# A change to a kernel

A Trainium2 kernel in raw Bass. Each change is traced through the code before it is run; then its result is given, and at the end why.

## The inputs

From the reference program:

~~~python
D_MODEL = 1024
BATCH = 1
SEQ = 512
DEPTH = 1
GRID_W = 64
CTX_LEN = 256
RET_HEADS = 8
RET_QK_DIM = 64
RET_V_DIM = 128
RET_QK_WIDTH = RET_HEADS * RET_QK_DIM
RET_V_WIDTH = RET_HEADS * RET_V_DIM
CHUNK = 128
ROPE_BASE = 10000.0
FOURIER_GROUPS = 4
FOURIER_GROUP_DIM = 128
FOURIER_WIDTH = FOURIER_GROUPS * FOURIER_GROUP_DIM
Q_OFF = 0
K_OFF = Q_OFF + RET_QK_WIDTH
V_OFF = K_OFF + RET_QK_WIDTH
G_OFF = V_OFF + RET_V_WIDTH
F_OFF = G_OFF + RET_V_WIDTH
IN_COLS = F_OFF + FOURIER_WIDTH
N_BRANCHES = 2
FFN_DIM = 2816
CONV_W = 3
N_MOD = 6
EPS = 1e-6
A_GROUPS = 8
A_WIDTH = 1024
A_GROUP_DIM = A_WIDTH // A_GROUPS
N_HEADS = 16
N_KV_HEADS = 4
HEAD_DIM = 64
B_WIDTH = N_HEADS * HEAD_DIM
KV_WIDTH = N_KV_HEADS * HEAD_DIM
WINDOW = 128
BLOCK = 128
N_EXPERTS = 16
CAPACITY_FACTOR = 2
D_EXPERT = 2048
OFF_U = 0
OFF_VA = OFF_U + A_WIDTH
OFF_Q = OFF_VA + A_WIDTH
OFF_K = OFF_Q + B_WIDTH
OFF_VB = OFF_K + KV_WIDTH
OFF_GATE = OFF_VB + KV_WIDTH
_drawn_inputs = setup_inputs
def setup_inputs(seed=0):
    out = dict(first_inputs(seed))
    for name, value in second_inputs(seed + 1).items():
        if name != "x":
            out[name + "_2"] = value
    return out
def setup_inputs(seed=0):
    import zlib
    import numpy as np
    out = dict(_drawn_inputs(seed))
    spreads = {}
    factors = {'b_mod': 4.787,
     'norm1_w': 4.223,
     'b_branch_gate': 8.0,
     'norm2_w': 3.28,
     'conv_b': 8.0,
     'ctx_2': 8.0,
     'c_ctx_2': 6.144,
     'b_ada_2': 5.752,
     'norm1_g_2': 8.0,
     'b_merge_gate_2': 8.0,
     'gmlp_ln_g_2': 8.0,
     'gmlp_ln_b_2': 8.0,
     'b_spatial_2': 8.0,
     'attn_sink_2': 8.0,
     'w_proj_b_2': 3.289,
     'norm2_g_2': 8.0}
    for name, (base, spread) in spreads.items():
        noise = np.random.default_rng([zlib.crc32(name.encode()), seed]).standard_normal(out[name].shape)
        drawn = base * np.exp(spread * noise) if base else spread * noise
        out[name] = __import__('jax').numpy.asarray(drawn.astype(out[name].dtype))
    for name, factor in factors.items():
        out[name] = (out[name] * factor).astype(out[name].dtype)
    return out
~~~

## The kernel

This version passes the check below. Parts that the changes do not touch are left out, as marked.

~~~python
from contextlib import ExitStack
import numpy as np
import concourse.bass as bass
from concourse import mybir
F32 = mybir.dt.float32
F32R = mybir.dt.float32r
ALU = mybir.AluOpType
ACT = mybir.ActivationFunctionType
AX = mybir.AxisListType
P = 128
D = 1024
KT = D // P
L = 512
# ... lines 14 to 27 left out
FG = 4
# ... lines 29 to 41 left out
CONST = {}
# ... lines 43 to 53 left out
def masked(n):
    return [(0, 0)] * (n > 0) + [(min(n, 1) + 1, 1)] * (n < TT - 1)
ACT_TURNS = 3
PE_MODS = 4
# ... lines 58 to 64 stand in the diff
    return sum(min(window(j)[4], ACT_TURNS) if by == "A" else max(window(j)[4] - ACT_TURNS, 0)
               for j in range(i))
class Banks:
    def __init__(self):
        self.tiles, self.where, self.units = [], {}, []
    def add(self, name, by, width=1):
        if width == 2 and len(self.units) % 2:
            self.units.append(None)
        i = len(self.tiles)
        assert name not in self.where, name
        nth = sum(1 for t in self.tiles if t[1] == by) + 1
        self.tiles.append((name, by, len(self.units), nth, width))
        self.where[name] = i
        self.units += [i] * width
    def skip(self, n):
        self.units += [None] * n
# ... lines 81 to 92 left out
def plan_banks():
# ... lines 94 to 104 left out
    for c in range(PE_MODS):
        b.add(("mod1", c), "A")
        b.add(("mod1", "T", c), "D")
        if c in (1, 2):
            b.skip(6)
# ... lines 110 to 115 left out
    b.skip(1)
# ... lines 117 to 137 left out
                b.add(("var", j - 1, g), "A")
    b.skip(2)
    for n in range(KT):
        b.add(("g", n), "A")
# ... lines 142 to 149 stand in the diff
    for n in range(KT):
        b.add(("out1", n), "D")
    norm("n2")
    for j in range(UPN):
# ... lines 154 to 185 left out
    b.skip(4)
    b.add(("vc2", 1), "A")
    b.skip(4)
# ... lines 189 to 204 left out
def build_two_blocks(nc, x, c, ctx, w_mod, w_in, ret_decay_f, ret_decay_b, w_ret_out, w_four_out,
# ... lines 206 to 208 left out
                     consts, rope, dft_len, dft_dim, dist, vectors, ctx_t, w_mod_rows, out):
    banks = plan_banks()
    es = ExitStack()
    with es:
# ... lines 213 to 231 left out
        ps = es.enter_context(nc.psum_tensor("ps", [P, 8 * 512], F32))
# ... lines 233 to 237 left out
        def at(off, *dims, rounded=False):
            n = int(np.prod(dims))
            assert off + n <= AW, (off, n)
            v = (arena_r if rounded else arena)[:, off:off + n]
            if len(dims) == 2:
                v = v.rearrange("p (a b) -> p a b", a=dims[0])
            if len(dims) == 3:
                v = v.rearrange("p (a b c) -> p a b c", a=dims[0], b=dims[1])
            if len(dims) == 4:
                v = v.rearrange("p (a b c d) -> p a b c d", a=dims[0], b=dims[1], c=dims[2])
            return v
        def slot(i, k):
            return slots[i % SLOTS][:, :].rearrange("p (k n) -> p k n", k=k)
        names = """landed0 landed1 landed2 landed3 landed4 landed5 landed6 landed7 chunk_free tile_full freed_a freed_d consts_in
            vecs_in half_low x_squared_odd ctx_in ctx_t_in first_mods bcast_in dve_chain pool_chain ones_ready silu_ready mods_ready high_ready low_ready
            loads_turn merged_high merged_low branch_high branch_low act_high act_low h_plain
            h_rounded h4_ready sq_ready sum_ready quarter_high final_ready root_ready ctx_squared x_squared g_quarter recip_ready scaled h_ready rope_cos rope_in q_ready kw_ready
            decay_ready qdec_ready dist_in table_in table_arg table_exp table_ready o_square g_ready
            merged_ready pair_in0 pair_in1 pair_in2 pair_in3 up_halves_in conv_mid gelu_ready act_ready ln_ready ln_stats ln_root ya_ready exp_done
# ... lines 257 to 263 stand in the diff
        def tile(name):
            w = banks.tiles[banks.where[name]][4]
            k = banks.bank(name)
            return ps[:, k * 512:k * 512 + 512 * w]
        filled = []
        def claim(pe, name):
            for by, count in banks.before(name):
                pe.wait_ge(FREED[by], count)
            return tile(name)
        def fill(name, last):
            assert banks.where[name] == len(filled), name
            filled.append(name)
            last.then_inc(S["tile_full"], 1)
        def wait_full(eng, name):
            eng.wait_ge(S["tile_full"], banks.where[name] + 1)
            return tile(name)
        evacuated = {"A": 0, "D": 0}
        def free(name, by, last):
            _, b, _, nth, _ = banks.tiles[banks.where[name]]
            evacuated[by] += 1
            assert b == by and nth == evacuated[by], name
            if last is None:
                nc.vector.sem_inc(FREED[by], 1)
            else:
                last.then_inc(FREED[by], 1)
        def wait_freed(eng, name):
            _, by, _, nth, _ = banks.tiles[banks.where[name]]
            eng.wait_ge(FREED[by], nth)
# ... lines 292 to 398 left out
        def wait_spent(sp, n):
            if order[n] in ROW_MODS:
                sp.wait_ge(S["mod_summed"], summed_mods(*order[n]))
            elif order[n] in last_tile:
                sp.wait_ge(S["tile_full"], banks.where[last_tile[order[n]]] + 1)
# ... lines 404 to 409 left out
        branches = {"m1": ((11264, FG), (0, KT)), "m2": ((0, KT), (4096, KT))}
# ... lines 411 to 415 left out
        SUM_TO = {2: 6, 3: 4, 4: 6, 6: 6}
# ... lines 417 to 460 left out
        rinvs = [[at(13440 + 512 * (2 * j + g), L) for g in range(2)] for j in range(2)]
        rinvs += [rinvs[0], [at(17792, L), at(10880, L)]]
        band = at(18304, P)
# ... lines 464 to 473 stand in the diff
        def branch_high(tag, p, k):
            return first_highs[tag][:, k, :] if p == 0 and k < 4 else (h_high, h_low)[p][:, k, :]
        act_highs = [at(14336, 4, L, rounded=True), h_high, h_low, at(11264, 2, L, rounded=True)]
# ... lines 477 to 552 left out
        def _(sp):
# ... lines 554 to 583 left out
            sp.wait_ge(S["tile_full"], banks.where["m2", "proj", "b", 1, 3] + 1)
# ... lines 585 to 595 left out
            for j in range(STEPS):
                for r in range(2):
                    if (j, r) == (STEPS - 1, 1):
                        continue
                    if r == 0:
                        sp.wait_ge(S["half_free"], 2 * j + 2)
# ... lines 602 to 619 left out
            for t in range(TT - 1):
                sp.wait_ge(S["out_ready"], 2 * t + 2)
                sp.dma_start(out[0, t * P:(t + 1) * P, :], out_sb[:, t, :]).then_inc(S["stored"], 16)
            for hh in range(2):
                sp.wait_ge(S["out_ready"], 2 * TT - 1 + hh)
                sp.dma_start(out[0, L - P:L, hh * 512:(hh + 1) * 512],
                             out_sb[:, TT - 1, hh * 512:(hh + 1) * 512]).then_inc(S["stored"], 16)
            sp.wait_ge(S["stored"], 16 * (TT + 1))
        @block.tensor
        def _(pe):
# ... lines 630 to 681 left out
            def norm_step(m, tag, width, k):
                first = SUM_TO.get(m, 0)
# ... lines 684 to 706 left out
            def mod_turn(tag, c):
# ... lines 708 to 712 left out
                fill((tag, "T", c), last)
            def mod_step(tag, c):
                w = slot(landed(pe, (tag, c)), KT)
                t = claim(pe, (tag, c))
# ... lines 717 to 720 left out
                fill((tag, c), last)
            def merge(tag):
                ready = 0 if tag == "m1" else FG + KT
                for i, (kind, part, nq) in enumerate(MERGE):
                    name = (tag, kind, part, nq)
                    tiles = [(*name, n) for n in range(4)]
                    if kind == "gate":
                        done = 3 if (tag, i) == ("m2", 0) else 0
                        feature_tiles(name, tiles[done:], h_parts, c0=done * P)
# ... lines 730 to 739 left out
            def route_bias_tile():
                pe.wait_ge(S["router_in"], 16)
                t = claim(pe, "rbias")
# ... lines 743 to 745 left out
                fill("rbias", last)
            def route_step(k):
                if k == 0:
                    pe.wait_ge(S["router_w"], 1)
                r = claim(pe, "router") if k == 0 else tile("router")
# ... lines 751 to 754 left out
                if k == KT - 1:
                    fill("router", last)
            def out_proj(tag, mtag, m, norm_tag):
# ... lines 758 to 762 left out
                for n in range(4, KT):
                    feature_tiles((tag, 1), [(tag, n)], x, c0=n % 4 * P,
# ... lines 765 to 786 left out
            def context_state():
                pe.wait_ge(S["kw_ready"], 4)
                wait_freed(pe, ("vc", 1, CT - 1))
                t = claim(pe, "S").rearrange("p (d j e) -> p d j e", d=2, j=4)
# ... lines 791 to 796 left out
                fill("S", last)
            def half_states():
                wait_freed(pe, ("v", 1, TT - 1))
                wait_freed(pe, ("kt", TT - 1))
                t = claim(pe, "KV").rearrange("p (d j e) -> p d j e", d=2, j=4)
# ... lines 802 to 807 left out
                fill("KV", last)
# ... lines 809 to 817 left out
            def scores(j, c):
                for g in range(2):
                    claim(pe, ("s", j, c, g))
                for i in range(2 * c, 2 * c + 2):
                    for g in range(2):
# ... lines 823 to 826 left out
                        if i % 2:
                            fill(("s", j, c, g), last)
            def weighted(j, g, start):
                t = claim(pe, ("o", j, g)) if start else tile(("o", j, g))
# ... lines 831 to 835 left out
                if not start:
                    fill(("o", j, g), last)
            def carried(j):
# ... lines 839 to 841 left out
                claim(pe, ("o", j, 1))
                for d in range(2):
                    for c in range(2):
                        src = state if c == d else half_state
                        for g in (1, 0):
# ... lines 847 to 850 left out
                            if g == 0 and d + c == 2:
                                fill(("o", j, 0), last)
            def variance(j):
                for g in range(2):
                    wait_freed(pe, ("o", j, g))
                    t = claim(pe, ("var", j, g))
                    fill(("var", j, g), pe.matmul(t, mean_ones[:, 0:P], osqs[g], start=True, stop=True))
# ... lines 858 to 868 left out
                if j:
                    variance(j - 1)
            for n in range(2):
                feature_tiles(("in1", 4 + n), [("g", 4 * n + i) for i in range(4)], h_parts)
# ... lines 873 to 891 stand in the diff
            first_tiles(("up", 0), [("up", 0, n) for n in range(4)], h_parts, "h_ready", 2 * KT)
            for j in range(1, UPN):
                feature_tiles(("up", j), [("up", j, n) for n in range(4)], h_parts)
            for j in range(6):
                kt = 4 if j < 5 else 2
                w = parts_of(("down", j), kt)
                for n in range(KT):
                    t = tile(("down", n)) if j else claim(pe, ("down", n))
# ... lines 900 to 905 left out
                    if j == 5:
                        fill(("down", n), last)
# ... lines 908 to 918 left out
            for i in range(2):
                feature_tiles(("in2", 1), [("u", 4 + i)], h_parts, c0=i * P)
            norm(4, "nf1", L, lambda: feature_tiles(("in2", 1), [("u", 6)], h_parts, c0=2 * P), 6)
            feature_tiles(("in2", 1), [("u", 7)], h_parts, c0=3 * P)
# ... lines 923 to 925 left out
            pe.wait_ge(S["stage2_in"], 16 * 4)
# ... lines 927 to 930 left out
            for cc in range(TT):
                pe.wait_ge(S["ln_ready"], cc + 1)
                for g in range(NG):
                    t = claim(pe, ("mix", g)) if cc == 0 else tile(("mix", g))
                    last = pe.matmul(t[:, cc * P:(cc + 1) * P], va[:, cc, g * P:(g + 1) * P], ws_t[:, g, :],
                                     start=True, stop=True)
                    if cc == TT - 1:
                        fill(("mix", g), last)
            feature_tiles(("in2", 4), [("q2", i) for i in range(1, 4)], h_parts, c0=P)
            feature_tiles(("in2", 5), [("q2", 4 + i) for i in range(4)], h_parts)
            feature_tiles(("in2", 6), [("k2", i) for i in range(2)], h_parts)
            token_tiles(("in2", 6), [("vb", t) for t in range(TT)], h_parts, c0=256, width=256)
            pe.wait_ge(S["h_ready"], 5 * KT)
            feature_tiles(("in2", 6), [("kc2", 1)], hc2_parts, width=LC, c0=P)
            feature_tiles(("in2", 6), [("kc2", 0)], hc2_parts, width=LC)
            token_tiles(("in2", 6), [("vc2", 0)], hc2_parts, c0=256, width=256)
# ... lines 947 to 1015 left out
            def first_gate(n):
                name = ("m2", *MERGE[0])
                feature_tiles(name, [(*name, n)], h_parts, c0=n * P)
# ... lines 1019 to 1022 left out
            for i in range(UNITS + 2):
# ... lines 1024 to 1039 left out
                if i == 0:
                    token_tiles(("in2", 6), [("vc2", 1)], hc2_parts, c0=256, width=256, t0=1)
# ... lines 1042 to 1074 left out
            pe.wait_ge(S["chosen_ready"], 1)
# ... lines 1076 to 1096 left out
            def gather(it, steps=range(STEPS)):
                pe.wait_ge(S["sel_ready"], it + 1)
                for j in steps:
                    for r in range(2):
# ... lines 1101 to 1107 left out
                        elif it == 0 and d == 1:
                            last.then_inc(S["xe_first"], 1)
            def widen(it, j, first, full):
                if it == 0 and first == 0 and j == 0:
                    pe.wait_ge(S["xe_first_kept"], 1)
# ... lines 1113 to 1118 left out
                for r in range(2):
# ... lines 1120 to 1133 left out
                    if it == 0 and first == 0 and r == 0:
                        la.then_inc(S["half_free"], 1)
                        lb.then_inc(S["half_free"], 1)
# ... lines 1137 to 1147 left out
            def weigh(it):
                b0 = weighed_at(it)
                pe.wait_ge(S["hmt_ready"], FQ * it + (FQ if b0 else 2))
                if it == 0:
                    pe.wait_ge(S["rank_masked"], 1)
# ... lines 1153 to 1165 left out
            def spread_rows(it):
                pe.wait_ge(S["x_added"], KT * it)
                for i, src in enumerate((mod_cols2[:, 40:48, 0], cols[:, 3, V1["final"]:V1["final"] + KT])):
# ... lines 1169 to 1171 left out
                    last.then_inc(S["rows_full"], 1)
# ... lines 1173 to 1180 left out
            for it in range(PAIRS):
# ... lines 1182 to 1191 left out
                if it == PAIRS - 1:
                    pe.wait_ge(S["rows_kept"], 4)
# ... lines 1194 to 1233 left out
        def _(act_e):
            A = act_e.activation
            def copy_out(name, dst, func=ACT.Copy, width=512, **kw_):
                t = wait_full(act_e, name)[:, 0:width]
                free(name, "A", A(dst, t, func, **kw_))
# ... lines 1239 to 1279 left out
            def round_h(nth, k, high, src):
                act_e.wait_ge(S["h_plain"], KT * {0: 0, 1: 1, 4: 2}[nth] + k + 1)
                A(high(k, 0, src.shape[2]), src[:, k, :], ACT.Copy).then_inc(S["h_rounded"], 1)
            issued = [0]
            def prepare(name):
                for i in next_splits(issued, name):
# ... lines 1286 to 1291 left out
                    A(slots_r[high_slot(i)][:, 0:n], slots[sl][:, 0:n], ACT.Copy).then_inc(S["high_ready"], 1)
# ... lines 1293 to 1296 left out
            def half_high(kind, i, q):
# ... lines 1298 to 1302 left out
                A(slots_r[high_slot(at_split)][:, c], slots[split[at_split] % RAW][:, c], ACT.Copy).then_inc(
# ... lines 1304 to 1313 left out
            def mod_rows(tag, c):
                if c >= 2:
                    wait_full(act_e, (tag, "T", c - 2))
                copy_out((tag, c), m_sb[:, c % 2, :])
            def rope_raw(tag, i, g, rawbuf, scale):
# ... lines 1319 to 1321 left out
                copy_out((tag, i), rawbuf[i] if g < 8 else rawbuf[:, i % 2, :], ACT.Copy, scale=scale)
            def branch_highs(tag, p, ks):
                for k in ks:
                    A(branch_high(tag, p, k), branch_views[tag][p][:, k, :], ACT.Copy).then_inc(
                        S["branch_high"], 1)
            def merge_gates(tag, vi):
                for i, (kind, part, nq) in enumerate(MERGE):
# ... lines 1329 to 1331 left out
                    if kind == "gate":
                        first = 8 if (tag == "m1") == (part == "a") else 0
                        for n in range(4):
                            if i == 3 and n == 1:
                                if tag == "m1":
                                    wait_freed(act_e, ("z", FG - 1))
# ... lines 1338 to 1341 left out
                            col = V1["b_gate"] + first + 4 * nq + n
                            copy_out((tag, "gate", part, nq, n), merge_views[tag]["ab".index(part)][:, 4 * nq + n, :],
# ... lines 1344 to 1346 left out
                    if i == 4:
                        if tag == "m1":
                            act_e.wait_ge(S["g_ready"], KT)
# ... lines 1350 to 1352 left out
                    if i == 7:
                        wait_full(act_e, (tag, "proj", "a", 1, 3))
                        for k in range(KT):
                            act_e.wait_ge(S["merged_ready"], (0 if tag == "m1" else KT) + k + 1)
                            A(h_high[:, k, :], merge_views[tag][0][:, k, :], ACT.Copy).then_inc(S["merged_high"], 1)
# ... lines 1358 to 1363 left out
            for k in range(0, KT, 2):
# ... lines 1365 to 1368 left out
                copy_out(("xT", k), xT[:, k, :])
# ... lines 1370 to 1390 left out
            A(ea, decay, ACT.Exp).then_inc(S["decay_exp"], 1)
            act_e.wait_ge(S["decay_ready"], 1)
            for d in range(2):
                for t in range(CT):
                    c0 = CONST["age"][0] + 2 * d + t
                    A(ctxw[:, d, t, :], lg[:, 8 * d:8 * d + 8], ACT.Exp, scale=cst[:, c0:c0 + 1]).then_inc(
                        S["decay_exp"], 1)
# ... lines 1398 to 1402 left out
            for t in range(CT):
                copy_out(("kc", t), kc[:, t, :])
# ... lines 1405 to 1411 left out
            def decay_table(h):
                if h >= 4:
                    wait_freed(act_e, ("s", h // 2 - 2, 1, h % 2))
                tb, c0, c1 = tables[h // 2 % 2][h % 2], P, 2 * P
                A(tb[:, 0:c0], dist_sb[:, 0:c0], ACT.Exp, scale=ea[:, 8 + h:9 + h])
                A(tb[:, c1:], dist_sb[:, c1:], ACT.Exp, scale=lg[:, h:h + 1])
                act_e.wait_ge(S["table_arg"], h + 1)
                A(tb[:, c0:c1], tb[:, c0:c1], ACT.Exp).then_inc(S["table_exp"], 1)
            def g_high(q):
# ... lines 1421 to 1426 left out
                A(slots_r[high_slot(g_split)][:, c], slots[split[g_split] % RAW][:, c], ACT.Copy).then_inc(
                    S["g_quarter"], 1)
            def keep_head(j, g):
# ... lines 1430 to 1433 left out
                free(("o", j, g), "A", A(obuf[:, 2 * j + g, :], t, ACT.Copy))
            act_e.wait_ge(S["dist_in"], 32)
# ... lines 1436 to 1439 left out
            A(carry[:, 1, :], qcol[:, 1, :], ACT.Exp, scale=-float(HALF)).then_inc(S["decay_exp"], 1)
# ... lines 1441 to 1443 left out
            for j in range(H1 // 2 + 1):
# ... lines 1445 to 1459 left out
                for g in range(2):
                    if j == 3:
                        act_e.wait_ge(S["o_square"], g + 1)
                    copy_out(("var", j - 1, g), rinvs[j - 1][g], ACT.Sqrt, bias=eps_col)
# ... lines 1464 to 1468 left out
            for n in range(KT):
                if n == 4:
                    prepare(("in1", 5))
                copy_out(("g", n), at(10240 + 512 * n, L), ACT.Silu)
            mod_load("mod1", 5)
            prepare(("in1", 6))
# ... lines 1475 to 1485 stand in the diff
                if k == 0:
                    mod_load("mod1", 11)
                if k == 3:
# ... lines 1489 to 1499 left out
            def round_act(k):
                act_e.wait_ge(S["act_ready"], k + 1 if k < FT - 2 else FT)
                A(act_high(k), act[:, k, :], ACT.Copy).then_inc(S["act_high"], 1)
# ... lines 1503 to 1524 left out
            def first_high(q):
# ... lines 1526 to 1529 left out
                A(slots_r[high_slot(first_in2)][:, c], slots[split[first_in2] % RAW][:, c], ACT.Copy).then_inc(
# ... lines 1531 to 1546 left out
            for k in range(0, KT // 2, 2):
                copy_out(("cT2", k), hc2[:, 2 * k:2 * k + 2, :].rearrange("p a b -> p (a b)"))
# ... lines 1549 to 1553 left out
            for n in range(KT):
# ... lines 1555 to 1561 left out
                copy_out(("u", n), ug[:, n, :], ACT.Gelu_apprx_tanh)
            norm_affine(5, hc2, LC, lambda k: scale_a[:, 1, k:k + 1], lambda k: mod_cols2[:, k, 1:2])
            for hh in range(2):
                prepare(("in2", 2 + hh))
                for t in range(TT):
                    copy_out(("va", hh, t), va[:, t, hh * 512:(hh + 1) * 512], ACT.Gelu_apprx_tanh)
# ... lines 1568 to 1570 left out
            for i in range(2):
                copy_out(("ws", i), ws_t[:, 4 * i:4 * i + 4, :].rearrange("p a b -> p (a b)"))
# ... lines 1573 to 1584 left out
            for t in range(TT):
                copy_out(("vb", t), vb[:, t, :], width=256)
            act_e.wait_ge(S["kdup_ready"], 1)
            t = wait_full(act_e, ("kc2", 0))
            for kv in range(2):
                for o in (0, 64):
                    last = A(kcdup[o:o + 64, kv, :], t[64 * kv:64 * kv + 64, 0:LC], ACT.Copy)
            free(("kc2", 0), "A", last)
            copy_out(("vc2", 0), vcx[:, 0, :], width=256)
# ... lines 1594 to 1613 left out
            def att_keep(i, u):
                act_e.wait_ge(S["at_full"], sum(window(x)[4] for x in range(i)) + u + 1)
                A(prob_ts[i % 2][:, 512 * u:512 * u + 512], ps[:, turn_bank(i, u) * 512:(turn_bank(i, u) + 1) * 512],
                  ACT.Copy).then_inc(S["at_kept_a"], 1)
            def gate_high(q):
# ... lines 1619 to 1623 left out
                last = A(slots_r[high_slot(gate_split)][:, c], slots[split[gate_split] % RAW][:, c], ACT.Copy)
# ... lines 1625 to 1627 left out
            for i in range(UNITS + 1):
# ... lines 1629 to 1631 left out
                if i < UNITS:
                    att_exp(i, 0)
                    if i == 0:
                        copy_out(("vc2", 1), vcx[:, 1, :], width=256)
# ... lines 1636 to 1646 left out
            def keep_tokens(t, hh):
                copy_out(("ht", t, hh), h2_tok[:, t, 512 * hh:512 * hh + 512], scale=recip[:, t:t + 1])
# ... lines 1649 to 1652 left out
            act_e.wait_ge(S["aff_read"], 1)
            free("affT", "A", A(aff_t[0:NE, :], wait_full(act_e, "affT")[0:NE, :], ACT.Copy))
# ... lines 1655 to 1660 left out
            def keep_gathered(it):
                for d in range(4):
                    if it == 0 and d == 0:
                        act_e.wait_ge(S["xe_first"], 1)
# ... lines 1665 to 1669 left out
                    if it == 0 and d == 1:
                        last.then_inc(S["xe_first_kept"], 1)
                last.then_inc(S["xe_low"], 1)
            keep_gathered(0)
            for it in range(PAIRS):
                free_before = LOOP_FREE + it * PAIR_CHUNKS
                if it == PAIRS - 1:
                    for i, dst in enumerate((g2_row, final_row)):
                        act_e.wait_ge(S["rows_full"], i + 1)
                        for hh in range(2):
                            A(dst[:, hh * 512:(hh + 1) * 512], ps[:, (4 + 2 * i + hh) * 512:(5 + 2 * i + hh) * 512],
                              ACT.Copy).then_inc(S["rows_kept"], 1)
# ... lines 1682 to 1688 left out
                for n in range(FQ):
                    act_e.wait_ge(S["hmt_full"], FQ * it + n + 1)
                    A(hmid_t[:, 4 * n:4 * n + 4, :].rearrange("p a b -> p (a b)"),
                      ps[:, (turned_at(it) + n) * 512:(turned_at(it) + n + 1) * 512], ACT.Copy).then_inc(
                          S["hmt_ready"], 1)
                if it + 1 < PAIRS:
                    keep_gathered(it + 1)
                    act_e.wait_ge(S["chunk_free"], free_before + PAIR_CHUNKS)
                    for hh in range(2):
                        A(y_sb[:, hh * 512:(hh + 1) * 512], ps[:, (4 + hh) * 512:(5 + hh) * 512],
                          ACT.Copy).then_inc(S["y_ready"], 1)
# ... lines 1700 to 1709 left out
        def _(ve):
# ... lines 1711 to 1718 left out
            def prepare(name):
                for i in next_splits(issued, name):
                    sl, n = split[i] % RAW, split_words(i)
                    ve.wait_ge(S["high_ready"], i + 1)
                    ve.tensor_tensor(slots_r[sl][:, 0:n], slots[sl][:, 0:n],
                                     slots_r[high_slot(i)][:, 0:n].bitcast(F32), ALU.subtract).then_inc(
# ... lines 1725 to 1735 left out
            def low_h(nth, k, high, low, src, shift=None):
                ve.wait_ge(S["h_rounded"], KT * nth + k + 1)
                if shift is not None:
                    ve.scalar_tensor_tensor(low(k, 0, L), src[:, k, :], shift(k), high(k, 0, L).bitcast(F32),
                                            ALU.add, ALU.subtract).then_inc(S["h_ready"], 1)
                    return
                ve.tensor_tensor(low(k, 0, src.shape[2]), src[:, k, :], high(k, 0, src.shape[2]).bitcast(F32),
                                 ALU.subtract).then_inc(S["h_ready"], 1)
            both_rows = [("mod2", c) for c in range(4)]
            def mod_sum(tag, c):
# ... lines 1746 to 1756 left out
                last.then_inc(S["mod_summed"], 1)
            def mod_columns(tag, c):
                cc, vi = (mod_cols, 0) if tag == "mod1" else (mod_cols2, 3)
                b = cols[:, vi, V1["b_mod"] + 4 * c:V1["b_mod"] + 4 * c + 4]
                if (tag, c) in ROW_MODS:
                    ve.wait_ge(S["mod_summed"], summed_mods(tag, c))
# ... lines 1763 to 1828 left out
                free(name, "D", ve.tensor_tensor(dst.rearrange("p (h e) -> p h e", e=DV), t,
                                                 wide(negmean[:, 4:8].unsqueeze(2), P, 4, DV), ALU.add))
            def merged_rest(tag, k):
                ve.wait_ge(S["merged_high"], (0 if tag == "m1" else KT) + k + 1)
                ve.tensor_tensor(merged_low[tag][:, k, :], merge_views[tag][0][:, k, :],
                                 h_high[:, k, :].bitcast(F32), ALU.subtract).then_inc(S["merged_low"], 1)
            def branch_rest(tag, p):
                done = (0 if tag == "m1" else FG + KT) + (branches[tag][0][1] if p else 0)
                for k in range(branches[tag][p][1]):
                    ve.wait_ge(S["branch_high"], done + k + 1)
                    ve.tensor_tensor(branch_lows[tag][p][:, k, :], branch_views[tag][p][:, k, :],
                                     branch_high(tag, p, k).bitcast(F32), ALU.subtract).then_inc(
# ... lines 1841 to 1859 left out
                        free(name, "D", ve.tensor_tensor(v, t, v, ALU.mult))
# ... lines 1861 to 1870 left out
                    free(name, "D", ve.scalar_tensor_tensor(xT[:, n, :], t, cc[:, gate + n, 0:1], xT[:, n, :],
                                                            ALU.mult, ALU.add))
            def projected(tag, cc):
# ... lines 1874 to 1890 left out
                free("rbias", "D", ve.tensor_copy(route_bias, wait_full(ve, "rbias")[:, 0:NE]))
# ... lines 1892 to 1896 left out
            for k in range(1, KT, 2):
# ... lines 1898 to 1901 left out
                free(("xT", k), "D", ve.tensor_copy(xT[:, k, :], wait_full(ve, ("xT", k))))
            norm_recip(0, "n1", L)
            norm_scale(0, "n1", xT, hT, L)
            def first_low(q):
# ... lines 1906 to 1908 left out
                return ve.tensor_tensor(slots_r[sl][:, c], slots[sl][:, c],
                                        slots_r[high_slot(0)][:, c].bitcast(F32), ALU.subtract)
# ... lines 1911 to 1930 left out
            ve.wait_ge(S["decay_exp"], 1)
# ... lines 1932 to 1943 left out
            ve.wait_ge(S["decay_exp"], 5)
# ... lines 1945 to 1953 left out
            for hh in range(2):
# ... lines 1955 to 1958 left out
                for t in range(TT):
                    centred(("v", hh, t), v1[:, t, hh * 512:(hh + 1) * 512])
                    if (hh, t) == (1, 1):
                        ss = wait_full(ve, "S")
                        free("S", "D", ve.tensor_copy(state[:, :, :, :].rearrange("p d j e -> p (d j e)"), ss))
                        for tt in range(TT):
                            kk = wait_full(ve, ("kt", tt)).rearrange("p (h e) -> p h e", e=DK)
                            free(("kt", tt), "D", ve.tensor_tensor(
# ... lines 1967 to 1973 left out
            def decayed(j, c):
                for g in range(2):
# ... lines 1976 to 1982 left out
                    free(("s", j, c, g), "D", last)
            def carry_states():
                ve.wait_ge(S["decay_exp"], 6)
# ... lines 1986 to 1991 left out
                free("KV", "D", last)
# ... lines 1993 to 2000 left out
            for i, q in enumerate((2, 3, 0, 1)):
                ve.wait_ge(S["g_quarter"], i + 1)
                c = slice(q * SLOT // 4, (q + 1) * SLOT // 4)
                last = ve.tensor_tensor(slots_r[sl][:, c], slots[sl][:, c],
                                        slots_r[high_slot(g_split)][:, c].bitcast(F32), ALU.subtract)
# ... lines 2006 to 2013 left out
            for n in range(KT):
# ... lines 2015 to 2017 left out
                ve.tensor_tensor(obuf[:, n, :], at(10240 + 512 * n, L), obuf[:, n, :], ALU.mult).then_inc(
                    S["g_ready"], 1)
                if n == 4:
                    mod_sum("mod1", 4)
            for t in range(2):
                wait_freed(ve, ("f", t))
                b = wait_full(ve, ("f", t + 2))
                last = ve.tensor_tensor(f_tok[:, 2 + t, :], f_tok[:, t, :], b, ALU.subtract)
                if t:
                    last.then_inc(S["f_ready"], 1)
                free(("f", t + 2), "D", ve.tensor_tensor(f_sums[:, t, :], f_tok[:, t, :], b, ALU.add))
            wait_freed(ve, ("f", TT - 1))
            ve.tensor_tensor(f_tok[:, 0, :], f_sums[:, 0, :], f_sums[:, 1, :], ALU.add)
            ve.tensor_tensor(f_tok[:, 1, :], f_sums[:, 0, :], f_sums[:, 1, :], ALU.subtract).then_inc(
                S["f_ready"], 1)
            mod_sum("mod1", 5)
            prepare(("in1", 6))
            mod_columns("mod1", 4)
# ... lines 2036 to 2044 stand in the diff
            ve.wait_ge(S["mods_ready"], 1)
            norm_scale(2, "n2", xT, hT, L, lambda k: scale_a[:, 2, k:k + 1],
                       split_h=(2, *h_parts, lambda k: mod_cols[:, 24 + k, 0:1]))
# ... lines 2048 to 2050 left out
            def act_rest(k0):
                for k in range(k0, min(k0 + 4, FT)):
                    ve.wait_ge(S["act_high"], k + 1)
                    ve.tensor_tensor(act_low_v[:, k, :], act[:, k, :], act_high(k).bitcast(F32),
                                     ALU.subtract).then_inc(S["act_low"], 1)
            mod_sum("mod2", UP_MODS[0])
            for j in range(UPN):
                for n in range(4):
# ... lines 2059 to 2063 left out
                    free(("up", j, n), "D", ve.scalar_tensor_tensor(
# ... lines 2065 to 2087 left out
            for n in range(KT):
                residual([("down", n)], 40, mod_cols, n)
                for q in {0: (0,), KT - 1: (1, 2, 3)}.get(n, ()):
# ... lines 2091 to 2093 left out
                    last = ve.tensor_tensor(slots_r[sl][:, c], slots[sl][:, c],
                                            slots_r[high_slot(first_in2)][:, c].bitcast(F32), ALU.subtract)
# ... lines 2096 to 2099 left out
            def context(k):
                free(("cT2", k), "D", ve.tensor_copy(hc2[:, 2 * k:2 * k + 2, :].rearrange("p a b -> p (a b)"),
# ... lines 2102 to 2119 left out
            ve.wait_ge(S["stage2_in"], 16 * 4)
# ... lines 2121 to 2134 left out
            for g in range(NG):
# ... lines 2136 to 2138 left out
                free(("mix", g), "D", ve.tensor_tensor(
# ... lines 2140 to 2194 left out
            def gate_low(q):
# ... lines 2196 to 2198 left out
                last = ve.tensor_tensor(slots_r[sl][:, c], slots[sl][:, c],
                                        slots_r[high_slot(gate_split)][:, c].bitcast(F32), ALU.subtract)
# ... lines 2201 to 2235 left out
            free("router", "D", ve.tensor_tensor(aff, r, wide(recip[:, 0:TT].unsqueeze(2), P, TT, NE), ALU.mult))
# ... lines 2237 to 2239 left out
            ve.tensor_tensor(aff, aff, wide(top.unsqueeze(2), P, TT, NE), ALU.subtract).then_inc(
# ... lines 2241 to 2247 left out
            for i in range(CAP // 8):
# ... lines 2249 to 2251 left out
                if i == 0:
                    ins.then_inc(S["aff_read"], 1)
                    ve.wait_ge(S["aff_read"], 1)
# ... lines 2255 to 2258 left out
            ve.tensor_tensor(chosen[0:NE, :], rt_work[0:NE, :], aff_t[0:NE, :], ALU.not_equal).then_inc(
                S["chosen_ready"], 1)
            ve.wait_ge(S["chosen_ready"], 1)
# ... lines 2262 to 2264 left out
            free("slotT", "D", ve.tensor_tensor(slot_of[:, :, :].rearrange("p a b -> p (a b)"),
# ... lines 2266 to 2299 left out
            ve.tensor_tensor(rank[0:NE, :], rank[0:NE, :], chosen[0:NE, :], ALU.mult).then_inc(S["rank_masked"], 1)
# ... lines 2301 to 2325 left out
            ve.wait_ge(S["rows_kept"], 4)
# ... lines 2327 to 2338 left out
        def _(po):
# ... lines 2340 to 2344 left out
            def rope_cosines(tag, i, g, cs, rawbuf, rcosbuf):
# ... lines 2346 to 2349 left out
                po.tensor_tensor(rcosbuf[:, i % 2, :], plain, cs[:, 0, :], ALU.mult).then_inc(
# ... lines 2351 to 2357 left out
            po.dma_start(dist_sb, dist[:, 0:3 * P]).then_inc(S["dist_in"], 16)
            po.dma_start(tpos, dist[:, 3 * P:3 * P + HALF]).then_inc(S["dist_in"], 16)
            po.wait_ge(S["dist_in"], 32)
            po.wait_ge(S["decay_ready"], 2)
            wait_full(po, ("v", 0, TT - 1))
            def table_argument(h):
                if h >= 4:
                    wait_freed(po, ("s", h // 2 - 2, 1, h % 2))
                c0, c1 = P, 2 * P
                tb, d = tables[h // 2 % 2][h % 2][:, c0:c1], dist_sb[:, c0:c1]
# ... lines 2368 to 2390 left out
                    table_diagonal(h)
                if j != 1:
                    decay_queries(max(j - 1, 0))
            decay_queries(H1 // 2 - 1)
# ... lines 2395 to 2401 stand in the diff
                    po.wait_ge(S["sq_ready"], KT * NTH_SQUARES[m] + k + 1)
                    if k > 1:
                        po.wait_ge(S["sum_ready"], SUMMED[m] + k - 1)
                    po.tensor_tensor(squares(m, k), squares(m, k), squares(m, k - 1),
# ... lines 2406 to 2426 left out
            po.dma_start(ln_rows[:, 0, :], gmlp_ln_g_2[0].partition_broadcast(P)).then_inc(S["stage2_in"], 16)
            po.dma_start(ln_rows[:, 1, :], gmlp_ln_b_2[0].partition_broadcast(P)).then_inc(S["stage2_in"], 16)
            po.dma_start(bs_rows[:, :, :], b_spatial_2[0].partition_broadcast(P)).then_inc(S["stage2_in"], 16)
            po.dma_start(ws_raw[:, :, :], w_spatial_2[0].rearrange("g p q -> p g q")).then_inc(
                S["stage2_in"], 16)
# ... lines 2432 to 2447 left out
def rope_table(angles, signs):
    return np.stack([np.cos(angles), signs[:, None] * np.sin(angles)], 1)
def shape_constants():
    f = np.float32
    c = np.zeros((P, NCONST), f)
# ... lines 2453 to 2455 left out
    p, n = np.arange(P)[:, None], np.arange(P)[None, :]
    put("ident", p == n)
    mask = np.zeros((P, 2, P), f)
    mask[:, 0] = np.where(n >= p, 0.0, -1e30)
    mask[:, 1] = np.where(n <= p, 0.0, -1e30)
    put("mask", mask.reshape(P, 2 * P))
    put("iota", np.arange(CAP)[None, :] + 1)
    put("slotcol", np.arange(P)[:, None] % CAP + 1)
    put("age", np.concatenate([LC - 1 - p, LC - 1 - P - p, p, P + p], 1))
    sel = np.zeros((P, 2), f)
# ... lines 2466 to 2469 left out
    t = np.arange(L)
    row, col = (t // 64).astype(f), (t % 64).astype(f)
    inv = (f(10000.0) ** (-np.arange(16, dtype=f) / f(16))).astype(f)
    a1 = np.concatenate([row[None] * inv[:, None], col[None] * inv[:, None]], 0)
    a1 = np.tile(a1, (4, 1)).astype(np.float64)
    r1 = rope_table(a1, np.where(np.arange(P) % 64 < 32, 1.0, -1.0)).astype(f)
# ... lines 2476 to 2483 stand in the diff
    return dict(consts=c, rope=r1,
                dft_len=np.ascontiguousarray(dl).astype(f),
                dft_dim=dd.astype(f), dist=dist.astype(f))
_INS = ["x", "c", "ctx", "c_ctx", "w_mod", "b_mod", "norm1_w", "w_in", "ret_decay_f", "ret_decay_b",
# ... lines 2488 to 2492 left out
def rows_of_outputs(w):
    return np.ascontiguousarray(w[0].T.reshape(12, 4, P, D).swapaxes(1, 2))
# ... lines 2495 to 2499 left out
def steps_of_pairs(w):
    rows = w.shape[2] // STEPS // P
    w = w.reshape(PAIRS, 2, STEPS, P, rows, w.shape[3])
    return np.ascontiguousarray(w.transpose(0, 2, 3, 4, 1, 5)).reshape(PAIRS, STEPS, P, 2 * SLOT)
def columns_of(v):
    return v.reshape(-1, P).T
def vector_columns(w):
    cols = np.zeros((P, 4, P), np.float32)
    first = dict(c=w["c"], c_ctx=w["c_ctx"], norm1=w["norm1_w"], norm2=w["norm2_w"], final=w["final_norm_w"],
# ... lines 2509 to 2512 left out
    for i, rows, at in ((0, first, V1), (1, dict(w0=conv[0], w1=conv[1]), V2),
# ... lines 2514 to 2518 left out
def rows_by_partition(a):
    return np.ascontiguousarray(a.reshape(-1, P, a.shape[-1]).swapaxes(0, 1))
def chunks_of_columns(w):
    w = w.reshape(w.shape[0] // P, P, w.shape[1] // 512, 512)
    return np.ascontiguousarray(w.transpose(2, 1, 0, 3))
VECTORS = ["c_ctx", "b_mod", "norm1_w", "b_branch_gate", "norm2_w", "conv_w", "conv_b", "final_norm_w",
           "b_ada_2", "norm1_g_2", "b_merge_gate_2", "norm2_g_2", "final_g_2"]
def kernel(**inputs):
# ... lines 2527 to 2530 left out
    tensors = {n: np.ascontiguousarray(inputs[n]) for n in _INS} | shape_constants()
# ... lines 2532 to 2536 left out
    first = tensors["w_mod"][0, :, 0:512 * PE_MODS].reshape(D, 2, PE_MODS, 256).swapaxes(1, 2)
    tensors["w_mod"] = chunks_of_columns(first.reshape(D, 512 * PE_MODS))
# ... lines 2539 to 2554 left out
~~~

## The check

Each version is built for the chip and then run in the instruction-level simulator with its race detector on. The run must end, and the outputs must be finite and agree with the reference within bounds. A version can fail by a data race, a semaphore race, a deadlock, NaN or inf, wrong values, a read of memory that it has not written, or a refusal by the build. The simulator fills memory that was never written with NaN and refuses most reads of bytes that still belong to an earlier tile.

## Change 1, to the kernel above

~~~diff
--- before.py
+++ after.py
@@ -58,7 +58,8 @@
 ROW_MODS = ([("mod1", c) for c in range(PE_MODS, 12)]
             + [("mod2", c) for c in (4, 5, 0, 6, 1, 7, 2, 8, 3, 9, 10, 11)])
 UP_MODS = [c for tag, c in ROW_MODS if tag == "mod2"]
-FA_PARTS = ((2, 256, 256), (3, 512, 256), (0, 0, 128), (1, 128, 128))
+FA_PARTS = ((2, 256, 128, 1, 2), (3, 512, 128, 1, 2), (0, 0, 64, 0, 4), (1, 128, 64, 2, 4))
+NYQ = L // 2
 def turn_bank(i, u):
     return 6 + (u + (window(i)[4] == 4)) % 2
 def turns_before(i, by):
@@ -142,8 +143,7 @@
     for t in range(TT):
         b.add(("f", t), "AD"[t // 2])
     for g in range(FG):
-        for m in range(2):
-            b.add(("fa", g, m), "A")
+        b.add(("fa", g), "A")
     for g in range(FG):
         b.add(("z", g), "D")
     merge("m1")
@@ -257,7 +257,7 @@
             kdup_ready as_half as_full nm_ready sink_arg sink_exp at_full at_kept_a at_kept_d
             r_ready pv_full pv_free row_ready aff_exp router_in router_w aff_ready rank_ready sel_ready wsel_full
             wsel_ready xe_full xe_low xe_high gate_full up_full silu_done hm_ready hmt_full hmt_ready y_ready sc_full x_added
-            f_ready stored decay_exp stage2_in mod_summed half_free xe_first xe_first_kept aff_read chosen_ready rank_masked last0 last1 last2 last3 late0 late1 late2 rows_full rows_kept
+            f_ready sine_kept stored decay_exp stage2_in mod_summed half_free xe_first xe_first_kept aff_read chosen_ready rank_masked last0 last1 last2 last3 late0 late1 late2 rows_full rows_kept
             yg_ready tok_full tok_squared tok_root tok_recip out_ready rows_in mod_landed0 mod_landed1 mod_landed2""".split()
         S = {n: es.enter_context(nc.semaphore(n)) for n in names}
         FREED = {"A": S["freed_a"], "D": S["freed_d"]}
@@ -464,10 +464,11 @@
         g_split = split.index(chunk_at["in1", 4])
         f_tok = at(5120, TT, 512)
         f_sums = at(11264, 2, 512)
-        fa = at(7168, FG, 2, L)
+        fa = at(7168, FG, L)
+        sine_part = at(9216, FG, NYQ)
         z = at(11264, FG, L)
         dftd = at(13312, 2, P)
-        dft_cols = at(14336, 2, 768)
+        dft_cols = at(14336, 768)
         act = at(0, FT, L)
         act_low_v = at(0, FT, L, rounded=True)
         first_highs = {"m1": at(9216, 4, L, rounded=True), "m2": at(16384, 4, L, rounded=True)}
@@ -873,19 +874,18 @@
             token_tiles(("in1", 6), [("f", t) for t in range(TT)], h_parts)
             pe.wait_ge(S["dist_in"], 64)
             for g in range(FG):
-                for m in range(2):
-                    t = claim(pe, ("fa", g, m))
-                    for k, c0, n in FA_PARTS:
-                        pe.wait_ge(S["f_ready"], 1 if k >= 2 else 2)
-                        o = c0 if k < 2 else 256
-                        last = pe.matmul(t[:, o:o + n], f_tok[:, k, g * P:(g + 1) * P], dft_cols[:, m, c0:c0 + n],
-                                         start=(k != 3), stop=(k != 2))
-                    fill(("fa", g, m), last)
+                t = claim(pe, ("fa", g)).rearrange("p (m k) -> p m k", m=2)
+                for k, c0, n, first, step in FA_PARTS:
+                    pe.wait_ge(S["f_ready"], 1 if k >= 2 else 2)
+                    last = pe.matmul(t[:, :, first:NYQ:step], f_tok[:, k, g * P:(g + 1) * P],
+                                     dft_cols[:, c0:c0 + 2 * n].rearrange("p (m n) -> p m n", m=2),
+                                     start=(k != 3), stop=(k != 2))
+                fill(("fa", g), last)
             for g in range(FG):
                 t = claim(pe, ("z", g))
-                wait_freed(pe, ("fa", g, 1))
-                pe.matmul(t, dftd[:, 0, :], fa[:, g, 0, :], start=True, stop=False)
-                fill(("z", g), pe.matmul(t, dftd[:, 1, :], fa[:, g, 1, :], start=False, stop=True))
+                wait_freed(pe, ("fa", g))
+                pe.matmul(t[:, NYQ + 1:L], dftd[:, 1, :], fa[:, g, NYQ + 1:L], start=True, stop=True)
+                fill(("z", g), pe.matmul(t[:, 0:NYQ + 1], dftd[:, 0, :], fa[:, g, 0:NYQ + 1], start=True, stop=True))
             merge("m1")
             out_proj("out1", "m1", 2, "n2")
             norm(2, "n2", L, k0=6)
@@ -1475,11 +1475,12 @@
             for t in range(2):
                 copy_out(("f", t), f_tok[:, t, :])
             mod_load("mod1", 6)
+            act_e.wait_ge(S["g_ready"], 8)
             for g in range(FG):
-                for m in range(2):
-                    if g == 0 and m == 0:
-                        act_e.wait_ge(S["g_ready"], 8)
-                    copy_out(("fa", g, m), fa[:, g, m, :])
+                copy_out(("fa", g), fa[:, g, :])
+            for g in range(FG):
+                A(sine_part[:, g, 1:NYQ], wait_full(act_e, ("z", g))[:, NYQ + 1:L], ACT.Copy).then_inc(
+                    S["sine_kept"], 1)
             merge_gates("m1", 0)
             prepare(("out1", 0))
             def between_out1(k):
@@ -2036,9 +2037,11 @@
             mod_columns("mod1", 5)
             for g in range(FG):
                 t = wait_full(ve, ("z", g))
-                ve.tensor_copy(z[:, g, :].rearrange("p (r four) -> p four r", four=4)[:, 0:4:2, :],
-                               t[:, 0:256].rearrange("p (j r) -> p j r", j=2))
-                free(("z", g), "D", ve.tensor_copy(z[:, g, 1:L:2], t[:, 256:512]))
+                ve.wait_ge(S["sine_kept"], g + 1)
+                ve.tensor_copy(z[:, g, 0:NYQ + 1:NYQ], t[:, 0:NYQ + 1:NYQ])
+                ve.tensor_tensor(z[:, g, 1:NYQ], t[:, 1:NYQ], sine_part[:, g, 1:NYQ], ALU.add)
+                free(("z", g), "D", ve.tensor_tensor(z[:, g, L - 1:NYQ:-1], t[:, 1:NYQ], sine_part[:, g, 1:NYQ],
+                                                     ALU.subtract))
             merged_tiles("m1")
             projected("out1", mod_cols)
             norm_recip(2, "n2", L)
@@ -2395,7 +2398,7 @@
             wait_full(po, ("o", H1 // 2 - 1, 1))
             po.dma_start(silu_row[:, 0, :], c[0].partition_broadcast(P)).then_inc(S["rows_in"], 16)
             po.wait_ge(S["g_ready"], KT)
-            po.dma_start(dft_cols[:, :, :], dft_len).then_inc(S["dist_in"], 16)
+            po.dma_start(dft_cols[:, :], dft_len).then_inc(S["dist_in"], 16)
             po.dma_start(dftd[:, :, :], dft_dim).then_inc(S["dist_in"], 16)
             def sum_squares(m):
                 for k in range(1, SUM_TO[m] + 1):
@@ -2476,8 +2479,10 @@
     k = np.arange(L)
     w = 2 * np.pi * ((k[:, None] * k[None, :]) % L) / L
     s = 1.0 / np.sqrt(L * 128.0)
-    dl = np.stack([np.cos(w), np.sin(w)], 1) * s
-    dl = np.concatenate([dl[0:P, :, 0::4], dl[0:P, :, 2::4], dl[0:P, :, 1::2], dl[P:2 * P, :, 1::2]], 2)
+    cs, sn = np.cos(w) * s, np.sin(w) * s
+    lone = np.concatenate([cs[0:P, L // 2:L // 2 + 1], sn[0:P, 4:L // 2:4]], 1)
+    dl = np.concatenate([cs[0:P, 0:L // 2:4], lone, cs[0:P, 2:L // 2:4], sn[0:P, 2:L // 2:4]]
+                        + [v[o:o + P, 1:L // 2:2] for o in (0, P) for v in (cs, sn)], 1)
     wd = 2 * np.pi * ((p * n) % P) / P
     dd = np.stack([np.cos(wd), -np.sin(wd)], 1)
     dist = np.concatenate([np.arange(3 * P)[None, :] - P - p, np.tile(np.arange(1, HALF + 1), (P, 1))], 1)
~~~

### Trace

1. Hunks in order.
 - `FA_PARTS` gains first column and step; `NYQ` = 256.
 - `plan_banks`: eight `("fa", g, m)` units become four `("fa", g)`.
 - New semaphore `sine_kept`.
 - Arena: `fa` 7168..9216, `sine_part` 9216..10240, `dft_cols` 14336..15104.
 - PE: strided `fa` matmuls, split `z` matmuls.
 - ACT: one copy per `fa`, then four sine copies out of the `z` banks.
 - DVE: `z` rebuilt by a copy, an add and a reversed subtract.
 - Pool: the DMA of `dft_len` takes a 2-D destination.
 - Host: `dl` is now 2-D.

2. Does the host table match `FA_PARTS`? `cs[0:P, 0:256:4]` is 64 columns (0..63). `lone` is 1 + 63 = 64 (64..127). The cosines and sines of 2, 6, .. fill 128..255. The odd columns give cos 128 and sin 128 for rows 0..127 (256..511), then the same for rows 128..255 (512..767). The total is 768. The offsets 256, 512, 0 and 128 with widths 2·128, 2·128, 2·64 and 2·64 land exactly on these.

3. Output columns of one `fa` bank, viewed as m = 2 by k = 256. Entry k=2 writes 1, 3, .., 255 in both halves (128 each), and k=3 writes the same. Entry k=0 writes 0, 4, .., 252 (64 each), and k=1 writes 2, 6, .., 254. All 512 words are written. At m=1, k=0 stands `lone`'s first column, cos at frequency 256. That is a multiple of 4, so `f_tok[:, 0]`, the sum of all four blocks, is the right input. Frequencies 2 mod 4 need alternating block signs, which is `f_tok[:, 1]` = sums0 − sums1. Odd ones need f0−f2 and f1−f3, which are `f_tok[:, 2]` and `f_tok[:, 3]`.

4. Do the start flags lose a partial sum? The Trainium skill's PSUM page says that a first matmul clears the written bits of the whole bank but no data. The order is k=2 (start), k=3 (no start, same words, bits set: it adds), k=0 (start), k=1 (start). The odd sum is finished before the next clear, and no later matmul adds. The `z` bank has two start matmuls on disjoint columns 257..511 and 0..256, so every word is written once.

5. Algebra of `z`. `t[:, 0:257]` is cos_d times cosine frequencies 0..256, where column 256 is the lone cosine. `t[:, 257:512]` is (−sin_d) times sine frequencies 1..255. Then z[k] = C + sine part for k = 1..255. For frequency 512−k the sine flips, so z = C − sine part. `z[:, g, L - 1:NYQ:-1]` visits 511, 510, .., 257, which is 255 elements against `t[:, 1:NYQ]`, also 255, and 511 pairs with k=1. `0:NYQ + 1:NYQ` gives 0 and 256, two on each side, where the sine is zero. The result is in natural order, as the old rearrangement produced.

6. Are the operands legal? Each DVE `tensor_tensor` has one PSUM input and one SBUF input, fp32, all at partition 0. ACT reads PSUM and writes SBUF. The moving operand holds 256 columns at most in `fa` and 257 in `z`, within one bank. The negative step is an ordinary element step along the partition. The Trainium skill's VectorE page counts steps of ±1 among normal patterns. Whether the library's slice accepts it is not printed, a small remaining risk.

7. Do ACT and DVE meet in a `z` bank? ACT reads after `wait_full(act_e, ("z", g))` and increments `sine_kept`. DVE waits for `g + 1` before its first PSUM read: 1 for g=0, 3 for g=2, 4 for g=3. Only ACT increments it, four times, in order. PE reuses the bank after `free(("z", g), "D", ..)`, which follows DVE's last op and therefore ACT's read as well. That wait closes it.

8. Is `sine_part` written over live bytes? 9216..10240 lay in the upper part of the old `fa`, which ended at 11264. Gate values begin at 10240 + 512n, so they do not touch it. The new writes come later than the old `fa` writes there, behind the same `g_ready` 8. New `fa` ends at 9216. On the far side, `first_highs["m1"]` begins at 9216. ACT overwrites it with rounded copies of `z`, and the printed guard is `wait_freed(act_e, ("z", FG - 1))`. That count comes from DVE's last subtract, after every read of `sine_part`. The lines between this guard and the next copy are left out, but rounding z needs z complete.

9. `f_sums` shares 11264..12288 with `z`. Its reads are two DVE ops, the second of which raises `f_ready` to 2, which PE needs before the even `fa` matmuls. Those come before `z` is full, so DVE's `z` writes follow them. `f_tok` is untouched.

10. Is there a cycle? Near here the units run f 0..3, fa 0..3, z 0..3, then `merge("m1")`. With eight banks, z g takes the bank of f g: f 0 and 1 are freed by ACT, 2 and 3 by DVE, all before. fa g takes the bank of g 4..7, freed by ACT. Merge tiles 0..3 take fa banks (ACT) and 4..7 take z banks (DVE). ACT's four sine waits need only z fills, which need `wait_freed(pe, ("fa", g))`, already issued by ACT. DVE reaches z after `mod_columns("mod1", 5)`, whose inputs ACT started earlier. No loop closes. The free counts agree too: `nth` is recomputed from the plan, with one `copy_out` per fa; `sine_part` copies free nothing.

11. What does dropping four units do later? Every later planned tile moves by four banks. Width-2 tiles stay even. `claim` computes its waits from the plan, so relative reuse stays sound. The attention and expert stages, however, name absolute banks: `turn_bank` returns 6 or 7, and `rows_kept` reads 4 + 2·i + hh. If ("vc2", 1) or the neighbouring `skip(4)` units were laid out for one fixed residue mod 8, a shift of 4 could put a planned tile under a fixed bank. The plan's lines 154 to 185 and 189 to 204, and the bank methods at 81 to 92, are left out, so the residue or a realignment cannot be formed. This stays open, as the one place where a bank race could arise.

12. DMA counts: `dft_len` still adds 16 and `dft_dim` 16, so `dist_in` reaches 64. The shapes [128, 768] agree on both sides provided the DRAM tensor is declared from the array; that line is left out. Pool issues both after `g_ready` KT, when the gate values under 13312..14336 have been read.

13. Weighing. Arithmetic, coverage, flags, the new semaphore and the arena reuse close on printed lines. The riskiest new access is DVE's read of `sine_part` beside the later rounded copies at 9216, closed by `wait_freed(act_e, ("z", FG - 1))`. The remaining doubt is the four-bank shift under the fixed banks, which would show as a race; a smaller one is the reversed slice at build. The forecast is a pass, with the bank shift as the main way it could fail.

Verdict before the run: it passes the check (chance of passing: 66 in 100).

### Result

The version failed with a data race.

~~~text
PsumBankConflict: PSUM bank conflict (core 0): Activation READ(ps) and the earlier PE WRITE(ps) both use PSUM bank 2, partitions 0-31, and nothing orders them: the earlier instruction is PE instruction #4488 and engine Activation is only synchronized with PE instructions through #4484.
Prior Instruction I-5352 :  PE Matmult out=[dt.float32@ps_set+1024:[[4096, 128], [1, 256]]] in=[dt.float32@arena_set+1189888:[[18432, 64], [1, 256]], dt.float32@arena_set+1183872:[[18432, 64], [1, 128]]] start_tensor_calc=True stop_tensor_calc=True tile_size=(64, 128) tile_position=(64, 0)  update:S[as_full]++1
Current Instruction I-10726 : ACT Activation wait:S[tile_full]>=245 out=[dt.float32@arena_set+12544:[[18432, 128], [1, 256]]] in=[dt.float32@ps_set+1024:[[4096, 128], [1, 256]], 0, 1, 0] func=ActivationFunctionType.Copy  update:S[freed_a]++1
~~~

## Trying a fix

Step 11 found it: four units vanished. ACT's 256-wide copy, waiting on `tile_full` 245, is likely `("vc2", 1)`; the shift moves it by four banks onto bank 2, written by PE's `as_full` matmul I-5352. The plan must regain four units; before `fa`, every reuse stays guarded.

~~~diff
--- before.py
+++ after.py
@@ -143,4 +143,5 @@
     for t in range(TT):
         b.add(("f", t), "AD"[t // 2])
+    b.skip(4)
     for g in range(FG):
         b.add(("fa", g), "A")
~~~

From `z` on, every planned tile regains its former bank, so the fixed attention and expert banks fit again. Each `fa` tile now follows an `f` tile, freed independently of `fa`. Each `z` tile follows a gate tile whose ACT free comes before the awaited `fa` free, and merge tiles follow `fa` and `z`. Tile counts do not change. What remains is a later fault or wrong values hidden by the early stop, a modest risk. Chance of passing: 88 in 100.

The patched version passed the check.

The run confirms that realigning the plan removes the race and that the outputs agree; it was not run on a chip. The patch cures the fault and keeps the whole change. It gives up no printed overlap: the `f` tiles that `fa` now follows are freed before DVE raises `f_ready` to 2, which PE awaits anyway. The try's name for the copy, and its "every reuse stays guarded", rest partly on left-out lines.

## Why change 1 failed

The rule that decides the case is the order between engines. Two engines that use one PSUM bank and quadrant need an order between them, even where neither wants the other's data. The simulator reports its absence, and the Trainium skill's PSUM page states the same rule. `claim` supplies that order only between tiles of the plan.

Before the change, the unit count put `("vc2", 1)` clear of the score banks that attention names outside the plan. No semaphore ordered its copy before the scores written next. The lines that choose the score banks are left out; that they lie outside the plan is inferred from the message and from the patch that passed. A chip would be harmed (not run): that page reports `PSUM_COLLISION` and wrong reads, and the scores may also overwrite the tile before it is copied.

The trace in hindsight. Step 11 reached the place and then let it go. It said "Every later planned tile moves by four banks" and that `turn_bank` is absolute, but treated a realignment further on as an open possibility, and step 13 forecast a pass.

What went unused is printed: `b.skip(4)`, `b.add(("vc2", 1), "A")`, `b.skip(4)`. Padding on both sides of one tile suggests a position chosen by hand against the attention banks. In the loop, under `if i == 0:`, PE fills that tile and ACT copies it after `att_exp(i, 0)`, so it is probably live while scores are written. A shift by half the banks, with no compensating skip in the diff, was therefore the leading risk. Step 11's "relative reuse stays sound" covers tiles that pass through `claim`, not the fixed banks.

The patched version keeps the lines that the arithmetic, flag, `sine_kept` and arena steps examined, and it passes in the simulator. Of step 10, two placements no longer apply: in the patched version `fa` g takes the bank of `f` g, and `z` g takes the bank of g 4..7.

To carry over. When a change adds or removes units in a rotating PSUM bank plan, take the net change ahead of each later tile modulo the eight banks; where it is not zero, check every such tile that is live beside code naming banks by absolute number, beginning with tiles that have hand-written skips around them.
